# A change to a kernel

A Trainium2 kernel in raw Bass. Each change is traced through the code before it is run; then its result is given, and at the end why.

## The inputs

From the reference program:

~~~python
D_MODEL = 1024
BATCH = 1
SEQ = 128
DEPTH = 2
DEC_BATCH = 1
DEC_SEQ = 256
PAST_LEN = 128
GRID_W = 64
N_BRANCH = 4
BRANCH_W = D_MODEL // 4
POOL_GROUPS = 4
POOL_GC = BRANCH_W // POOL_GROUPS
POOL_WINDOWS = (2, 4, 8, 16)
DA_HEADS = 4
DA_HD = BRANCH_W // DA_HEADS
DA_D = DA_HD // 2
FT_GROUPS = 4
FT_GC = BRANCH_W // FT_GROUPS
MLA_HEADS = 4
MLA_NOPE = 64
MLA_ROPE = 32
MLA_V = 64
MLA_QK = MLA_NOPE + MLA_ROPE
Q_LORA = 192
KV_LORA = 128
FFN_HIDDEN = 2816
CONV_W = 3
ROPE_BASE = 10000.0
EPS = 1e-6
Q_BLOCK = 128
GATE_COLS = N_BRANCH * D_MODEL
POOL_COLS = BRANCH_W
DA_COLS = 3 * DA_HEADS * DA_HD
FT_COLS = BRANCH_W
MLA_COLS = Q_LORA + KV_LORA + MLA_ROPE
IN_COLS = GATE_COLS + POOL_COLS + DA_COLS + FT_COLS + MLA_COLS
IN_SPLITS = [GATE_COLS, GATE_COLS + POOL_COLS, GATE_COLS + POOL_COLS + DA_COLS,
             GATE_COLS + POOL_COLS + DA_COLS + FT_COLS]
kernel_name = 'hybrid_diffusion_prefix_trunk_step'
~~~

The reference program's inputs, by name, type and shape:

~~~text
x_prompt: float32 [1, 128, 1024]
x_sample: float32 [1, 256, 1024]
c: float32 [1, 1024]
c_ctx: float32 [1024]
cache_diff_k: float32 [1, 2, 128, 4, 64]
cache_diff_v: float32 [1, 2, 128, 4, 64]
cache_mla_ckv: float32 [1, 2, 128, 128]
cache_mla_krope: float32 [1, 2, 128, 32]
w_ada: float32 [2, 1024, 6144]
b_ada: float32 [2, 6144]
g_norm1: float32 [2, 1024]
g_norm2: float32 [2, 1024]
w_in: float32 [2, 1024, 5728]
pool_w: float32 [2, 4, 64, 64]
pool_scale: float32 [2, 256]
diff_qnorm: float32 [2, 32]
diff_knorm: float32 [2, 32]
diff_lambda: float32 [2, 4, 32]
diff_subln: float32 [2, 64]
mla_qa_norm: float32 [2, 192]
w_uq: float32 [2, 192, 384]
mla_kv_norm: float32 [2, 128]
w_ukv: float32 [2, 128, 512]
mla_qnorm: float32 [2, 96]
mla_knorm: float32 [2, 96]
w_branch: float32 [2, 4, 256, 1024]
w_out: float32 [2, 1024, 1024]
w_up: float32 [2, 1024, 5632]
conv_w: float32 [2, 3, 5632]
conv_b: float32 [2, 5632]
w_down: float32 [2, 2816, 1024]
~~~

## The kernel

This version passes the check below. Parts that the changes do not touch are left out, as marked.

~~~python
import math
from contextlib import ExitStack
import concourse.bass as bass
from concourse import mybir
F32 = mybir.dt.float32
F32R = mybir.dt.float32r
ACT = mybir.ActivationFunctionType
ALU = mybir.AluOpType
AX = mybir.AxisListType.X
P = 128
D = 1024
KD = D // P
DEPTH = 2
CTX, LAT, PAST = 128, 256, 128
L0 = CTX
TOK = CTX + LAT
GRID_W = 64
HEADS = 4
HD = 64
DAD = 32
QKW = 96
NOPE, ROPE, VW = 64, 32, 64
QL, KVL = 192, 128
FFN = 2816
FB = FFN // P
EPS = 1e-6
WINDOWS = (2, 4, 8, 16)
UNIT = KD * P
SLOTS = 4
U_MIX, U_GATE, U_BR, U_OUT, U_UP, U_DN = 13, 32, 8, 8, 2 * FB, 3 * KD
# ... lines 31 to 36 left out
SKIP = 7
ADA = 48
HEAD = 16
# ... lines 40 to 59 stand in the diff
SINGLE = (16, 17)
UQ_BANK, UK_BANK = (3, 2, 6, 7), (2, 6, 7, 4)
FOURIER_BANK, POOL_BANK = (5, 2, 6), (3, 7)
STEPS = 24
MIX = ["xa0", "xa1", "q0", "q1", "k0", "k1", "xc0", "xc1", "v0", "v1", "cq", "ckv", "cqr"]
PJ = {n: i for i, n in enumerate(("xa0", "xa1", "xc0", "xc1", "q0", "q1", "k0", "k1", "cq", "ckv", "cqr"))}
SPLIT_ORDER = (0, 1, 4, 5, 2, 3, 6, 7)
SQUARES = 5
# ... lines 68 to 70 left out
SUM_BANK = (4, 3)
GATED = 4
MERGED_AT = [BRANCH.index((d, 3)) + 1 for d in range(KD)]
HEAD_PARAMS = 8 + 8 + ADA
PCOL, _n = {}, 0
for _name, _w in (("g1", 8), ("g2", 8), ("b_ada", ADA), ("conv_w", 3 * 2 * FB), ("conv_b", 2 * FB),
# ... lines 77 to 80 left out
    PCOL[_name] = (_n, _n + _w)
    _n += _w
PW = _n
SQUARED = ("q0", "q1", "k0", "k1", "cq", "ckv", "cqr")
CCOL = {n: (i * P, (i + 1) * P) for i, n in enumerate(("ones", "ident", "ones32", "ones64"))}
# ... lines 86 to 88 left out
CCOL["spread"] = (10 * P, 11 * P)
CW = 11 * P
# ... lines 91 to 94 left out
HALF_C, HALF_L = CTX // 2 + 1, LAT // 2 + 1
HALVES = HALF_C + HALF_L
TF_L = TF_C + 2 * HALF_C
# ... lines 98 to 104 stand in the diff
    return slice(h % 2 * NOPE, h % 2 * NOPE + NOPE)
class Links:
    def __init__(self, eng, sem):
        self.eng, self.sem, self.n = eng, sem, 0
    def __call__(self, ins):
        self.n += 1
# ... lines 111 to 117 stand in the diff
        def tile(name, width, offset, dt=F32, parts=P):
            offset = -(-offset // 32) * 32
            return nc.alloc_sbuf_tensor_at(name, [parts, width], dt, offset=offset), offset + 4 * width
        def sem(name):
            return ctx.enter_context(nc.semaphore(name))
        def blocks(t, width=TOK):
            return t[:, :].rearrange("p (k t) -> p k t", t=width)
        o = nc.sbuf_base
# ... lines 126 to 131 stand in the diff
            wlo.append(tile(f"w_lo{s}", UNIT, o, F32R)[0])
            t, o = tile(f"w_raw{s}", UNIT, o)
            raw.append(t)
            t, o = tile(f"w_hi{s}", UNIT, o, F32R)
            whi.append(t)
        ada, ada_at = [], o
        for s in range(2):
            t, o = tile(f"ada{s}", UNIT, o)
            ada.append(t)
        par, o = tile("params", PW, o)
        cn, o = tile("consts", CW, o)
        ca, o = tile("cached", HC, o)
        wide_t, o = tile("wide", KD * TOK, o)
        mod_t, o = tile("mod", ADA * 2, o)
        sc1_t, o = tile("scale1", 2 * KD, o)
        sc2_t, o = tile("scale2", 2 * KD, o)
        cond_t, o = tile("cond", 2 * KD, o)
# ... lines 149 to 154 stand in the diff
        tc, o = tile("time_consts", TW, tail)
        wa_t, o = tile("window_a", 2 * PADDED, o)
        wb_t, o = tile("window_b", 2 * PADDED, o)
# ... lines 158 to 177 left out
        rt_t, rt_end = tile("rope_tmp", 2 * LAT, nc.sbuf_usable_end - 4 * 2 * LAT - 32)
        assert o <= rt_end - 4 * 2 * LAT and rt_end <= nc.sbuf_usable_end, (o, nc.sbuf_usable_end)
        brh_t, o = tile("branch_hi", 6 * TOK, att, F32R)
        brl_t, _ = tile("branch_lo", 8 * TOK, first_at, F32R)
        mhi_t, o = tile("merged_hi", KD * TOK, o, F32R)
        mlo_t, o = tile("merged_lo", KD * TOK, o, F32R)
        ms_t, ms_end = tile("merge_sum", 4 * TOK, val_at)
        assert ms_end <= att
# ... lines 186 to 193 stand in the diff
        start_raw, start_hi, start_lo = [], [], []
        o, free = top, []
        for end in (rs_at, val_at):
# ... lines 197 to 204 left out
        start_ada_buf = [tile("start_ada0", 2 * UNIT, ada_at)[0]]
        o = rt_end - 4 * 2 * LAT - 4 * 2 * UNIT * (START_ADA - 1)
        assert o >= val_at
        for n in range(1, START_ADA):
            t, o = tile(f"start_ada{n}", 2 * UNIT, o)
            start_ada_buf.append(t)
        assert o <= rt_end - 4 * 2 * LAT
        late = blocks(late_t)
        x, ahi, alo, wide = blocks(x_t), blocks(ahi_t), blocks(alo_t), blocks(wide_t)
        mhi, mlo, br, pj = blocks(mhi_t), blocks(mlo_t), blocks(br_t), blocks(pj_t)
        brl, brh = blocks(brl_t), blocks(brh_t)
        ghi, glo = blocks(ghi_t), blocks(glo_t)
        qm, km, kmp = blocks(qm_t), blocks(km_t), blocks(kmp_t, PAST)
# ... lines 218 to 224 stand in the diff
        branch_hi = [brh[:, SPLIT_ORDER.index(b)] if b < 6 else ahi[:, b] for b in range(8)]
        branch_bank = [BRANCH_BANK[BRANCH.index((d, n))] for d in range(KD) for n in range(4)]
        ftmp = ft_t[:, :].rearrange("p (a n t) -> p a n t", a=2, n=4)
        gates = [blocks(gate_a)[:, g] if g < PREP_GATES else blocks(gate_b)[:, g - PREP_GATES]
                 for g in range(U_GATE)]
        rs = blocks(rs_t, TOK + PAST)
# ... lines 231 to 235 left out
        zz, fa = blocks(z_t), blocks(fa_t, 4 * P)
        win_a, win_b, counts = blocks(wa_t, PADDED), blocks(wb_t, PADDED), blocks(tc[:, 0:2 * TOK])
# ... lines 238 to 243 left out
        def pc(name, a=0, b=None, p0=0, p1=P):
            lo, hi = PCOL[name]
            return par[p0:p1, lo + a:(hi if b is None else lo + b)]
        def cc(name, p0=0, p1=P, a=0, b=None):
            lo, hi = CCOL[name]
            return cn[p0:p1, lo + a:(hi if b is None else lo + b)]
        def strip(g):
            return slice(32 * g, 32 * g + 32)
        def head_sums():
            return cn[:, CCOL["ones32"][0]:CCOL["ones32"][1]:4]
        def head_spread(g):
            return cn[strip(g), CCOL["spread"][0]:CCOL["spread"][1]]
        def row_spread(g):
            return cn[strip(g), CCOL["ident"][0] + 32 * g:CCOL["ident"][0] + 32 * g + 1].to_broadcast([32, QKW])
        bank = [ctx.enter_context(nc.psum_tensor(f"bank{i}", [P, 512], F32)) for i in range(8)]
        RANGES = ((0, CTX, 0), (L0, TOK, 1))
        TILES = (0, L0, L0 + P)
        raw_loaded = [sem(f"raw_loaded{s}") for s in range(SLOTS)]
# ... lines 262 to 267 stand in the diff
        start_w_hi, start_w_lo, start_shift = sem("start_w_hi"), sem("start_w_lo"), sem("start_shift")
        start_read = sem("start_read")
# ... lines 270 to 275 left out
        hi_ready, lo_ready, unit_done, ada_done = sem("hi_ready"), sem("lo_ready"), sem("unit_done"), sem("ada_done")
# ... lines 277 to 280 left out
        mod_read = sem("mod_read")
# ... lines 282 to 304 left out
        FROM = 1
        block = ctx.enter_context(nc.Block())
        @block.sync
        def _(sp):
            def load_ada(n):
                c = RING[n]
                sp.wait_ge(ada_done, max(RING[n - 2] + 1, HEAD) if n >= 2 else HEAD)
                sp.dma_start(ada[n % 2][:, :], ada_w[c - HEAD:c - HEAD + 1, :, :].rearrange("a p n -> (a p) n")).then_inc(ada_loaded[n % 2], 16)
            def load_norm_ada(l, n):
                c = NORM_ADA[l] + n
                sp.dma_start(norm_ada[n][:, :], ada_w[c - HEAD:c - HEAD + 1, :, :].rearrange("a p n -> (a p) n")
# ... lines 316 to 323 stand in the diff
            for h in range(2):
                c0, c1 = h * KD // 2 * TOK, (h + 1) * KD // 2 * TOK
                sp.dma_start(x_t[:, c0:c1], x_in[:, c0:c1]).then_inc(x_loaded[h], 16)
            sp.dma_start(par[:, 0:HEAD_PARAMS], params[0:1, :, 0:HEAD_PARAMS].rearrange("a p n -> (a p) n")
                         ).then_inc(head_par_loaded, 16)
            for j in range(KD):
                if j >= START_ADA:
                    sp.wait_ge(ada_done, 2 * (j - START_ADA + 1))
                sp.dma_start(start_ada_buf[j % START_ADA][:, :], start_ada[j:j + 1, :, :].rearrange("a p n -> (a p) n")
                             ).then_inc(start_ada_loaded[j % START_ADA], 16)
                sp.dma_start(start_raw[j][:, :], start_w[j:j + 1, :, :].rearrange("a p n -> (a p) n")
                             ).then_inc(start_w_loaded[j], 16)
            for l in range(DEPTH):
                def load_unit(u, i=0):
                    n = l * UNITS + i * SLOTS + u - SKIP
                    if n >= SLOTS:
                        sp.wait_ge(unit_done, FROM + SKIP + n - SLOTS + 1)
                    sp.dma_start(raw[n % SLOTS][:, :],
                                 stream[n:n + 1, :, :].rearrange("a p n -> (a p) n")
                                 ).then_inc(raw_loaded[n % SLOTS], 16)
                def load_params(c0, c1, done):
                    sp.dma_start(par[:, c0:c1], params[l:l + 1, :, c0:c1].rearrange("a p n -> (a p) n")).then_inc(done, 16)
# ... lines 346 to 348 left out
                load_params(HEAD_PARAMS, PW, par_loaded)
                sp.dma_start(ca[:, :], caches[l:l + 1, :, :].rearrange("a p n -> (a p) n")).then_inc(par_loaded, 16)
# ... lines 351 to 361 stand in the diff
                    load_unit(u)
                    if l == 0 and u - SLOTS in MIX_ADA:
                        load_ada(ring)
                        load_ada(ring + 1)
                        ring += 2
                last = RING.index(ATTN_ADA[l]) + sum(ADA_STEP[l]) + ADA_TAIL[l]
                for i in range(STEPS):
                    for _ in range(ADA_STEP[l][i]):
                        if ring < last:
                            load_ada(ring)
                            ring += 1
# ... lines 373 to 375 left out
                sp.wait_ge(gated_ready, FROM + (l + 1) * KD * 4)
                for n in range(4):
                    load_norm_ada(l, n)
                for u in range(O0 + SLOTS, P0 + SLOTS):
                    load_unit(u)
# ... lines 381 to 395 stand in the diff
                                     ).then_inc(head_par_loaded, 16)
                if l < DEPTH - 1:
                    for n, u in enumerate(range(D0 + SLOTS, UNITS + SLOTS)):
                        load_unit(u)
                        if n == 1:
# ... lines 401 to 410 stand in the diff
            for k0, k1 in ((0, 6), (6, 7), (7, 8)):
                sp.wait_ge(x2_ready, FROM + (DEPTH - 1) * KD + k1)
                sp.dma_start(y_out[:, k0 * TOK:k1 * TOK], x_t[:, k0 * TOK:k1 * TOK]).then_inc(y_stored, 16)
            sp.wait_ge(y_stored, 48)
            sp.wait_ge(stored, 16 * 4 * DEPTH)
        @block.gpsimd
        def _(pool):
            nc.gpsimd.memset(small[:, 0:1], EPS).then_inc(eps_ready, 1)
            own = Links(pool, pool_own)
            for l in range(DEPTH):
                def sum_squares(n):
                    at = (l * 2 + n - 1) * SQUARES
                    pool.wait_ge(sq_ready, at + 2)
                    own(nc.gpsimd.tensor_tensor(wide[:, 0:2, :], wide[:, 0:2, :], wide[:, 2:4, :], ALU.add))
                    pool.wait_ge(sq_ready, at + 3)
                    own(nc.gpsimd.tensor_tensor(wide[:, 4, :], wide[:, 4, :], wide[:, 5, :], ALU.add))
                    own.wait(1)
                    own(nc.gpsimd.tensor_tensor(wide[:, 0, :], wide[:, 0, :], wide[:, 1, :], ALU.add))
                    own.wait()
                    nc.gpsimd.tensor_tensor(wide[:, 0, :], wide[:, 0, :], wide[:, 4, :], ALU.add).then_inc(sq_summed, 1)
                if l > 0:
                    sum_squares(0)
                G, pieces = nc.gpsimd, ((PAD, 0, CTX), (2 * PAD + CTX, L0, LAT))
# ... lines 434 to 460 left out
                pool.dma_start(k_out[l:l + 1, :, :].rearrange("a p n -> (a p) n").rearrange("p (b t) -> p b t", t=CTX),
                               pj[:, PJ["k0"]:PJ["k1"] + 1, 0:CTX]).then_inc(stored, 16)
# ... lines 463 to 483 left out
                for d in range(KD):
# ... lines 485 to 490 left out
                    nc.gpsimd.tensor_tensor(msum[:, d % 4, :], g[:, 0, :], g[:, 1, :], ALU.add).then_inc(merged_ready, 1)
                sum_squares(1)
        @block.scalar
        def _(act):
# ... lines 495 to 510 left out
            for l in range(DEPTH):
# ... lines 512 to 530 left out
                def norm(n):
# ... lines 532 to 536 left out
                    if n == 0 and l > 0:
                        act.wait_ge(shift_ready, l)
# ... lines 539 to 553 left out
                for u in range(U_MIX):
# ... lines 555 to 563 left out
                    if name in PJ:
                        rows = QKW if name == "cqr" else P
                        b = u if u < (3 if l else SKIP) else u % 2
                        A(pj[0:rows, PJ[name], :], bank[b][0:rows, 0:TOK], ACT.Copy).then_inc(mix_out, 1)
# ... lines 568 to 571 left out
                    if name in SQUARED:
                        i, rows = SQUARED.index(name), NOPE if name == "cqr" else P
                        act.wait_ge(mix_out, l * U_MIX + u + 1)
                        A(wide[0:rows, i, :], pj[0:rows, PJ[name], :], ACT.Square).then_inc(psq, 1)
# ... lines 576 to 698 left out
                for i in range(FB // 2):
                    for j in range(2):
# ... lines 701 to 705 left out
                        act.wait_ge(mlp_lo, FROM + l * FB + i * 2 + j)
# ... lines 707 to 732 left out
        def _(dve):
# ... lines 734 to 737 left out
            V.tensor_scalar(condx, condx, 1.0, None, ALU.add).then_inc(setup, 1)
# ... lines 739 to 741 left out
            V.tensor_tensor(conds[:, :, 0:2], condx, cond_t[:, :].rearrange("p (k c) -> p k c", c=2), ALU.mult).then_inc(cond_ready, 1)
            for s in (unit_done, x1_ready, x2_ready, av_done, av_out, turned_out, mla_roped, da_roped, gated_ready,
                      mod_read):
# ... lines 745 to 747 left out
            turned_mod = blocks(rt_t, STRIP)
            for h in range(2):
                dve.wait_ge(x_loaded[h], 16)
                xs = x[:, 4 * h + 2:4 * h + 4, :]
                V.tensor_tensor(wide[:, 4 * h + 2:4 * h + 4, :], xs, xs, ALU.mult).then_inc(start_sq_dve, 1)
                dve.wait_ge(start_sq_dve, h + 1)
                dve.wait_ge(start_sq_act, h + 1)
                V.tensor_tensor(wide[:, 4 * h:4 * h + 2, :], wide[:, 4 * h:4 * h + 2, :], wide[:, 4 * h + 2:4 * h + 4, :],
                                ALU.add).then_inc(start_sq_sum, 1)
            own = Links(dve, dve_own)
            for l in range(DEPTH):
# ... lines 759 to 765 left out
                def modulation(at, q):
                    b, c0 = mod_bank(at, q)
                    k0, t0 = 8 * CHUNK[q], LAT if q == 4 else 0
# ... lines 769 to 782 stand in the diff
                    own.wait()
                    own(V.scalar_tensor_tensor(out, mod[:, k0:k0 + KD, :], 1.0,
                                               pc(gain).unsqueeze(2).to_broadcast([P, KD, 2]), ALU.add, ALU.mult))
                def norm(n):
                    scale, shift = (sc1, mod[:, 0:8, :]) if n == 0 else (sc2, mod[:, 24:32, :])
                    own.wait()
                    dve.wait_ge(rstd_ready, l * 2 + n + 1)
                    for k in range(KD + 1):
                        if k < KD:
                            for a, b, c in RANGES:
# ... lines 793 to 800 stand in the diff
                                ins = V.scalar_tensor_tensor(alo[:, k - 1, a:b], wide[:, k - 1, a:b], shift[:, k - 1, c:c + 1],
                                                             ahi[:, k - 1, a:b].bitcast(F32), ALU.add, ALU.subtract)
# ... lines 803 to 807 left out
                def start_norm(j):
                    c0 = j * 2 * STRIP
                    turned_block = rt_t[:, c0:c0 + 2 * STRIP].rearrange("p (b c) -> p b c", c=STRIP)
                    dve.wait_ge(ada_done, 2 * (j + 1))
# ... lines 812 to 815 left out
                    else:
                        turn.then_inc(mod_read, 2)
                        dve.wait_ge(mod_read, FROM + 2)
                    V.tensor_tensor(mod[:, j:2 * KD:KD, :], turned_block[:, :, 0:2],
                                    pc("b_ada", 0, 2 * KD)[:, j:2 * KD:KD].unsqueeze(2).to_broadcast([P, 2, 2]), ALU.add
                                    ).then_inc(start_shift, 1)
                    dve.wait_ge(start_shift, j + 1)
                    own(V.scalar_tensor_tensor(sc1[:, j:j + 1, :], mod[:, KD + j:KD + j + 1, :], 1.0,
                                               pc("g1", j, j + 1).unsqueeze(2).to_broadcast([P, 1, 2]), ALU.add, ALU.mult))
                    own.wait()
                    dve.wait_ge(rstd_ready, 1)
                    for a, b, c in RANGES:
                        ins = V.scalar_tensor_tensor(wide[:, j, a:b], x[:, j, a:b], sc1[:, j, c:c + 1], rsn[:, a:b],
                                                     ALU.mult, ALU.mult)
# ... lines 830 to 832 left out
                    for a, b, c in RANGES:
                        ins = V.scalar_tensor_tensor(alo[:, j, a:b], wide[:, j, a:b], mod[:, j, c:c + 1],
                                                     ahi[:, j, a:b].bitcast(F32), ALU.add, ALU.subtract)
                    ins.then_inc(norm_lo, 1)
                if l == 0:
                    dve.wait_ge(head_par_loaded, 16)
                    for j in range(KD):
                        start_norm(j)
# ... lines 841 to 848 stand in the diff
                    dve.wait_ge(par_loaded, 32 * l + 32)
                    own(V.tensor_tensor(lp, lam[:, :, 0, :], lam[:, :, 1, :], ALU.mult))
# ... lines 851 to 856 left out
                    own(V.tensor_tensor(GSUB, pc("subln"), pc("one_minus_init"), ALU.mult))
                for u in range(1 if l else SKIP + 1, U_MIX):
# ... lines 859 to 861 left out
                    if u == U_MIX - 2:
                        for i, (name, gain) in enumerate((("q0", "qn"), ("q1", "qn"), ("k0", "kn"), ("k1", "kn"))):
                            dve.wait_ge(da_spread, l * 4 + i + 1)
                            r = pj[:, PJ[name], :]
                            V.scalar_tensor_tensor(r, r, pc(gain), bank[2 + i][:, 0:TOK], ALU.mult, ALU.mult).then_inc(da_normed, 1)
                    if u == U_MIX - 1:
                        for i, (n0, n1) in enumerate((("q0", "q1"), ("k0", "k1"))):
# ... lines 869 to 877 left out
                            V.tensor_tensor(xs, xs, tmp, ALU.add).then_inc(da_roped, 1)
# ... lines 879 to 908 left out
                for h in range(HEADS):
                    dve.wait_ge(uq_spread, l * HEADS + h + 1)
                    V.scalar_tensor_tensor(qm[0:QKW, h, :], qm[0:QKW, h, :], pc("mqn", p1=QKW), bank[UQ_BANK[h]][0:QKW, 0:TOK],
                                           ALU.mult, ALU.mult).then_inc(uq_normed, 1)
                split(G0 + 6)
                def rope(i):
# ... lines 915 to 927 left out
                    V.tensor_tensor(xs, xs, tmp, ALU.add).then_inc(mla_roped, 1)
                split(G0 + 7)
                for h in range(HEADS):
                    dve.wait_ge(uk_spread, l * HEADS + h + 1)
                    V.scalar_tensor_tensor(km[0:QKW, h, :], km[0:QKW, h, :], pc("mkn", p1=QKW), bank[UK_BANK[h]][0:QKW, 0:TOK],
                                           ALU.mult, ALU.mult).then_inc(uk_normed, 1)
                dve.wait_ge(ukrs, (l + 1) * 2)
                V.scalar_tensor_tensor(kmp_t[0:QKW, :], kmp_t[0:QKW, :], pc("mkn", p1=QKW),
                                       rs_t[0:QKW, 4 * TOK:4 * TOK + 512], ALU.mult, ALU.mult).then_inc(uk_normed, 1)
# ... lines 937 to 949 left out
                def maxima(i):
# ... lines 951 to 957 left out
                    V.tensor_scalar(small[:, c + 2:c + 2 + maps], small[:, c:c + maps],
                                    -(DAD if i < 12 else QKW) ** -0.5, None, ALU.mult).then_inc(nm_ready, 1)
                for i in range(STEPS):
# ... lines 961 to 979 left out
                    if maps == 2:
                        own(V.tensor_tensor(ri[:, 1:2], ri[:, 1:2], NEGLAM, ALU.mult))
                        own(V.tensor_scalar(a0, a0, ri[:, 0:1], None, ALU.mult))
                        own.wait()
                        V.scalar_tensor_tensor(a0, exps[:, i % 2, 1, 0:n], ri[:, 1:2], a0, ALU.mult, ALU.add).then_inc(probs_ready, 1)
                    else:
                        V.tensor_scalar(a0, a0, ri[:, 0:1], None, ALU.mult).then_inc(probs_ready, 1)
                    if i == 18:
                        dve.wait_ge(av_out, FROM + l * 6 + 3)
                        for b in range(2):
                            dve.wait_ge(subrs, l * 2 + b + 1)
                            r = br[:, 2 + b, :]
# ... lines 992 to 1000 stand in the diff
                    dve.wait_ge(mrg_hi, l * KD + d + 1)
                    V.scalar_tensor_tensor(mlo[:, d, :], msum[:, d % 4, :], 0.5, mhi[:, d, :].bitcast(F32),
                                           ALU.mult, ALU.subtract).then_inc(mrg_lo, 1)
                for d, n in BRANCH:
# ... lines 1005 to 1014 left out
                    V.scalar_tensor_tensor(gated[d % GATED][:, n, :], gates[n * KD + d], 1.0,
                                           bank[branch_bank[4 * d + n]][:, 0:TOK],
                                           ALU.add, ALU.mult).then_inc(gated_ready, 1)
# ... lines 1018 to 1042 left out
                for i in range(FB // 2):
                    for j in range(2):
                        u = P0 + 2 * j
                        p = l * FB + i * 2 + j
                        f = ftmp[:, j]
                        split(u + 3, i)
                        for m in range(2):
# ... lines 1050 to 1052 left out
                            before, behind = pc("conv_w", col, col + 1), pc("conv_w", 4 * FB + col, 4 * FB + col + 1)
                            for a, e, _ in RANGES:
                                own(V.scalar_tensor_tensor(f[:, m, a + 1:e], b[:, a:e - 1], before, f[:, m, a + 1:e],
                                                           ALU.mult, ALU.add))
                            own.wait()
                            for a, e, _ in RANGES:
                                ins = V.scalar_tensor_tensor(f[:, m, a:e - 1], b[:, a + 1:e], behind, f[:, m, a:e - 1],
                                                             ALU.mult, ALU.add)
                            ins.then_inc((conv_g, conv_v)[m], 1)
                        dve.wait_ge(mlp_tanh, p + 1)
                        own(V.scalar_tensor_tensor(f[:, 2, :], f[:, 2, :], 1.0, f[:, 0, :], ALU.add, ALU.mult))
                        own.wait()
                        dve.wait_ge(conv_v, FROM + p + 2)
                        V.scalar_tensor_tensor(f[:, 3, :], f[:, 2, :], 0.5, f[:, 1, :], ALU.mult, ALU.mult).then_inc(mlp_full, 1)
                        split(u + 4, i)
# ... lines 1068 to 1088 stand in the diff
            T = nc.tensor
            def modulate(w, c):
                at, q, k = ADA_ORDER[c]
                b, c0 = mod_bank(at, q)
                n = 2 * P
                for strip in range(4):
                    p0 = STRIP * strip
                    ins = T.matmul(bank[b][p0:p0 + STRIP, c0:c0 + n], conds[:, k, :], w[:, strip * n:(strip + 1) * n],
                                   start=k == 0, stop=k == KD - 1)
                ins.then_inc(ada_done, 1)
            def ring_ada(c0, c1):
# ... lines 1100 to 1120 stand in the diff
                    n = l * UNITS + i * SLOTS + u - SKIP
                    pe.wait_ge(hi_ready, n + 1)
                    pe.wait_ge(lo_ready, n + 1)
                def dense(out, u, ws, hi, lo, first=True, last=True):
                    s = (l * UNITS + u - SKIP) % SLOTS
                    n = len(ws)
                    for k, w in enumerate(ws):
# ... lines 1128 to 1133 left out
                def group(u, banks, hi, lo, wait, lag=0):
                    half = KD // 2
                    outs = [bank[b][:, 0:TOK] for b in banks]
                    for k in range(KD):
# ... lines 1138 to 1144 left out
                        at = k - lag
# ... lines 1146 to 1150 left out
                def square_sums(n):
                    out, at = bank[SUM_BANK[n]][:, 0:TOK], (l * 2 + n - 1) * SQUARES
                    pe.wait_ge(sq_summed, l * 2 + n)
                    T.matmul(out, cc("ones"), wide[:, 0, :], start=True, stop=False)
                    pe.wait_ge(sq_ready, at + SQUARES - 1)
                    T.matmul(out, cc("ones"), wide[:, KD - 2, :], start=False, stop=False)
                    pe.wait_ge(sq_ready, at + SQUARES)
# ... lines 1158 to 1166 left out
                def start_modulate(j):
# ... lines 1168 to 1177 left out
                    ins.then_inc(ada_done, 2)
# ... lines 1179 to 1221 left out
                for u in range(3 if l else SKIP, U_MIX):
                    if MIX[u] == "v0":
                        values(u)
                    elif MIX[u] in PJ:
# ... lines 1226 to 1239 left out
                    if l == 0 and MIX[u] != "v1" and u + (MIX[u] == "v0") in MIX_ADA:
                        c = HEAD + 2 * MIX_ADA.index(u + (MIX[u] == "v0"))
                        ring_ada(c, c + 2)
                def gate(g):
                    u = G0 + g
                    unit_ready(u)
                    if g < 2:
                        pe.wait_ge(mix_out, (l + 1) * U_MIX - 1 + g)
                    else:
# ... lines 1249 to 1255 stand in the diff
                T.matmul(bank[6][:, 0:TOK], cc("ones", 0, NOPE), wide[0:NOPE, 6, :], start=False, stop=True).then_inc(pss, 1)
                gate(1)
# ... lines 1258 to 1342 left out
                def pair_scores(i):
# ... lines 1344 to 1347 left out
                    rows = [slice(r * DAD, (r + 1) * DAD) for r in range(4)]
# ... lines 1349 to 1462 left out
                for i in range(U_UP // SLOTS - 1):
                    for j in range(SLOTS):
# ... lines 1465 to 1472 stand in the diff
                        for q in range(3):
                            u = D0 + 3 * d + q
                            unit_ready(u, i * 3)
                            k0 = q * KD
                            n = min(KD, FB - k0)
# ... lines 1478 to 1487 stand in the diff
    cn = np.zeros((P, CW), f)
    def put(name, a):
        cn[:a.shape[0], CCOL[name][0]:CCOL[name][0] + a.shape[1]] = a
    put("ident", np.eye(P))
    put("ones", np.ones((P, P)))
    put("spread", np.kron(np.ones((4, 1)), np.kron(np.eye(4), np.eye(8)[:, 0:1] * np.ones((1, 32)))))
# ... lines 1494 to 1500 left out
    t = np.arange(LAT)
    for name, fn in (("cos", np.cos), ("sin", np.sin)):
        rows = fn((t // GRID_W).astype(f)[None, :] * inv[:, None])
        cols = fn((t % GRID_W).astype(f)[None, :] * inv[:, None])
        s = -1 if name == "sin" else 1
        put(name, np.tile(np.concatenate([s * rows, rows, s * cols, cols]), (4, 1)))
    tc = np.zeros((P, TW), f)
    for n_tok, t0, f0 in ((CTX, 0, TF_C), (LAT, L0, TF_L)):
        tt = np.arange(n_tok)
        tiles = n_tok // P
        for g, w in enumerate(WINDOWS):
# ... lines 1512 to 1515 left out
        for q, m in enumerate((np.cos(ang) * s, -np.sin(ang) * s)):
# ... lines 1517 to 1520 left out
    return cn, tc
def kernel(**inputs):
# ... lines 1523 to 1526 left out
    f = np.float32
    def units(a, n):
# ... lines 1529 to 1535 stand in the diff
        wi = w["w_in"][l]
        g, base = wi[:, :4 * D], 4 * D
        xa, qkv, xc, ml = np.split(wi[:, base:], [256, 256 + 768, 256 + 768 + 256], axis=1)
        last = np.zeros((D, P), f)
# ... lines 1540 to 1542 left out
        s = stream[l * UNITS:(l + 1) * UNITS]
        s[0:G0] = units(mix, U_MIX)
        v = MIX.index("v0")
        s[v:v + 2] = mix[:, v * P:(v + 2) * P].reshape(2, KD // 2, P, 2 * P).transpose(0, 2, 1, 3).reshape(2, P, UNIT)
        s[G0:B0] = units(g, U_GATE)
        s[B0:O0] = units(w["w_branch"][l].reshape(D, D), KD)
        s[O0:P0] = units(w["w_out"][l], KD)
        up = units(w["w_up"][l], 2 * FB)
        s[P0:D0:2], s[P0 + 1:D0:2] = up[:FB], up[FB:]
        dn = w["w_down"][l].reshape(FB, P, KD, P).transpose(2, 1, 0, 3)
        for q in range(3):
            part = dn[:, :, q * KD:(q + 1) * KD]
            s[D0 + q::3, :, 0:part.shape[2] * P] = part.reshape(KD, P, -1)
        m = w["w_ada"][l].reshape(KD, P, 6, 8, 4, STRIP).transpose(2, 0, 1, 4, 3, 5).reshape(6, KD, P, UNIT)
        for c, (at, q, k) in enumerate(ADA_ORDER):
            if at == l:
                ada[c] = m[CHUNK[q], k]
# ... lines 1560 to 1564 left out
        put("b_ada", w["b_ada"][l].reshape(ADA, P).T)
        put("conv_w", w["conv_w"][l].reshape(3, 2, FB, P).transpose(3, 0, 2, 1).reshape(P, -1))
        put("conv_b", w["conv_b"][l].reshape(2, FB, P).transpose(2, 1, 0).reshape(P, -1))
        put("pool_scale", w["pool_scale"][l].reshape(2, P).T)
# ... lines 1569 to 1574 left out
        put("lam", np.broadcast_to(w["diff_lambda"][l].reshape(1, -1), (P, 4 * DAD)))
# ... lines 1576 to 1583 left out
        for b in range(2):
            for q in range(2):
                c = PCOL["pool_w"][0] + b * P + q * HD
                par[l, q * HD:(q + 1) * HD, c:c + HD] = w["pool_w"][l][2 * b + q]
        cache[l, :, 0:256] = w["cache_diff_k"][0, l].reshape(PAST, 2, P).transpose(2, 1, 0).reshape(P, 256)
# ... lines 1589 to 1594 stand in the diff
    x_in = np.zeros((P, KD, TOK), f)
    x_in[:, :, 0:CTX] = w["x_prompt"][0].reshape(CTX, KD, P).transpose(2, 1, 0)
    x_in[:, :, L0:] = w["x_sample"][0].reshape(LAT, KD, P).transpose(2, 1, 0)
# ... lines 1598 to 1604 stand in the diff
    nc = bacc.Bacc("TRN2", target_bir_lowering=False, num_devices=1)
    args = {k: nc.dram_tensor(k, v.shape, F32, kind="ExternalInput").ap() for k, v in arrays.items()}
    args |= {k: nc.dram_tensor(k, v, F32, kind="ExternalOutput").ap() for k, v in outs.items()}
    program(nc, **args)
    got = run_bass_kernel_spmd(nc, [arrays], core_ids=[0]).results[0]
    y = np.asarray(got["y_out"]).reshape(P, KD, TOK)
    y_prompt = y[:, :, 0:CTX].transpose(2, 1, 0).reshape(1, CTX, D)
    y_sample = y[:, :, L0:].transpose(2, 1, 0).reshape(1, LAT, D)
    k = np.asarray(got["k_out"]).reshape(DEPTH, P, 2, CTX).transpose(0, 3, 2, 1).reshape(1, DEPTH, CTX, HEADS, HD)
    v = np.asarray(got["v_out"]).reshape(1, DEPTH, CTX, HEADS, HD)
    ckv = np.asarray(got["ckv_out"]).transpose(0, 2, 1).reshape(1, DEPTH, CTX, KVL)
    kr = np.asarray(got["krope_out"]).transpose(0, 2, 1).reshape(1, DEPTH, CTX, ROPE)
    return tuple(np.ascontiguousarray(a) for a in (y_prompt, y_sample, k, v, ckv, kr))
~~~

## The check

Each version is built for the chip and then run in the instruction-level simulator with its race detector on. The run must end, and the outputs must be finite and agree with the reference within bounds. A version can fail by a data race, a semaphore race, a deadlock, NaN or inf, wrong values, a read of memory that it has not written, or a refusal by the build. The simulator fills memory that was never written with NaN and refuses most reads of bytes that still belong to an earlier tile. The race detector takes semaphore waits and drains, with what follows from them, as order. Queue order serves between TensorE's matmuls and transposes, except in the row-tile case below; on another engine it does not order a compute instruction's write after an earlier compute instruction's read, whatever the distance. It also counts as data races, when nothing orders them, two engines on one PSUM bank and 32-partition quadrant, reads included; two matmuls from different row tiles of one tiling mode into one bank and quadrant; and two Pool instructions in which different Q7 cores both read or both write the same 16 partitions, the cores being counted from each operand's start partition. A wait on an engine's compute instruction covers its earlier compute instructions. Most reads of SBUF or PSUM bytes last written under another tensor's name are refused, padding included.

## Change 1, to the kernel above

~~~diff
--- before.py
+++ after.py
@@ -40,20 +40,23 @@
 START_ADA = 6
 WARM = 11
 CHUNK = (1, 0, 2, 3, 4, 5)
-ADA_ORDER = ([(0, q, k) for q in range(6) for k in range(KD)]
-             + [(1, 0, k) for k in range(KD)]
-             + [(1, q, k) for q in (1, 2) for k in range(4)]
-             + [(1, q, k) for q in (1, 2) for k in range(4, KD)]
-             + [(1, q, k) for q in range(3, 6) for k in range(KD)])
+ADA_ORDER = [(0, q, k) for q in range(6) for k in range(KD)] + [(1, q, k) for q in range(3, 6) for k in range(KD)]
 ADA_AT = {unit: c for c, unit in enumerate(ADA_ORDER)}
-ATTN_ADA = (HEAD + KD, 72)
+READ_AT = {pair: n for n, pair in enumerate([(0, q) for q in range(6)] + [(1, q) for q in range(3, 6)])}
+ATTN_ADA = (HEAD + KD, 56)
 MIX_ADA = (7, 9, 10, 12)
-NORM_ADA = (40, 88)
-UP_ADA, DOWN_ADA, HOLE_ADA = 48, 56, 64
-RING = [*range(16, 40), *range(48, 64), *range(72, 88)]
-ADA_STEP = ([0] * 12 + [2, 0, 2, 2, 0, 2, 0, 2, 0, 2, 2, 2],) * 2
+NORM_ADA = (40, 64)
+HOLE_ADA = 48
+RING = [*range(16, 40), *range(56, 64)]
+ADA_STEP = ([0] * 12 + [2, 0, 2, 2, 0, 2, 0, 2, 0, 2, 2, 2], [0] * 12 + [2, 0, 2, 0, 2, 0, 2, 0, 0, 0, 0, 0])
 ADA_TAIL = (0, 0)
-MOD_STEP = {18: 3}
+MOD_STEP = ({18: 3}, {})
+ROWS = [(q, e) for q in range(3) for e in range(KD)]
+ROW_OPS = 2 * len(ROWS)
+UP_ROWS = 2 * (FB // 2)
+DOWN_ROWS = [UP_ROWS + n for n in (4, 8, 11, 14, 17, 20, 23, 26)]
+HOLE_LOW = 3
+ROW_LOADS = (0, 1, 3, 5, 7, 9, 11, 13, 14, 16, 18, 20)
 STRIP = 32
 PREP_GATES = 8
 SCORE_BANK = (2, 3, 6, 7)
@@ -98,7 +101,7 @@
 TW = TF_L + 2 * 2 * HALF_L
 HC = 2 * PAST + HEADS * HD + PAST + PAST
 def mod_bank(layer, q):
-    return (6, 0) if (layer, q) == (1, 2) else (7, 2 * P * (q % 2))
+    return 7, 2 * P * (q % 2)
 def score_bank(i, m):
     return SCORE_BANK[2 * (i % 2) + m] if i < 12 else SCORE_BANK[i % 2 if i not in SINGLE else 0]
 def half(h):
@@ -111,7 +114,7 @@
         return ins.then_inc(self.sem, 1)
     def wait(self, but=0):
         self.eng.wait_ge(self.sem, self.n - but)
-def program(nc, stream, start_w, ada_w, start_ada, params, caches, consts, time_consts, x_in, cond,
+def program(nc, stream, start_w, ada_w, ada_rows, start_ada, params, caches, consts, time_consts, x_in, cond,
             y_out, k_out, v_out, ckv_out, krope_out):
     ctx = ExitStack()
     with ctx:
@@ -126,6 +129,7 @@
         x_t, o = tile("x", KD * TOK, o)
         ahi_t, o = tile("act_hi", KD * TOK, o, F32R)
         late_t, _ = tile("gated_late", KD * TOK, o)
+        alo_at = -(-o // 32) * 32
         alo_t, o = tile("act_lo", KD * TOK, o, F32R)
         raw, whi, wlo = [], [], []
         for s in range(SLOTS):
@@ -149,6 +153,7 @@
         conds_t, o = tile("cond_silu", STRIP * KD, o)
         condx_t, o = tile("cond_raw", 2 * KD, o)
         sm, o = tile("small", 24, o)
+        bias_t, o = tile("bias_next", KD * 3, o)
         top = o
         gate_a, o = tile("gates_a", PREP_GATES * TOK, top)
         tail = o
@@ -186,8 +191,11 @@
         assert o <= nc.sbuf_usable_end, (o, nc.sbuf_usable_end)
         ghi_t, o = tile("mlp_hi", FB * TOK, top, F32R)
         glo_t, o = tile("mlp_lo", FB * TOK, o, F32R)
-        heada_t, heada_end = tile("ada_head_a", 8 * UNIT, o)
-        assert heada_end <= rt_end - 4 * 2 * LAT
+        heada_t, heada_end = tile("ada_head_a", (KD - HOLE_LOW) * UNIT, o)
+        headb_t, _ = tile("ada_head_b", HOLE_LOW * UNIT, alo_at)
+        spread_t, spread_end = tile("cond_spread", 2 * D, heada_end)
+        prod_t, prod_end = tile("row_products", D, spread_end)
+        assert prod_end <= rt_end - 4 * 2 * LAT
         norm_ada = [tile(f"ada_norm{n}", UNIT, top + 4 * UNIT * a)[0] for n, a in enumerate((0, 1, 2, 3, 4, 5, 8, 9))]
         ft_t, o = tile("mlp_tmp", 2 * 4 * TOK, o)
         assert o <= nc.sbuf_usable_end, (o, nc.sbuf_usable_end)
@@ -218,7 +226,9 @@
         val, vm = blocks(val_t, HEADS * HD), blocks(vm_t, HEADS * VW)
         conds = blocks(conds_t, STRIP)
         condx = condx_t[:, :].rearrange("p (k c) -> p k c", c=2)
-        heada = blocks(heada_t, UNIT)
+        heada, headb, spread = blocks(heada_t, UNIT), blocks(headb_t, UNIT), blocks(spread_t, D)
+        hole = [headb[:, n] for n in range(HOLE_LOW)] + [heada[:, n] for n in range(KD - HOLE_LOW)]
+        cond_rows = nc.dram_tensor("cond_rows", (2, KD, P), F32, kind="Internal").ap()
         mod, sc1, sc2 = blocks(mod_t, 2), blocks(sc1_t, 2), blocks(sc2_t, 2)
         gated = [wide[:, 0:4, :], wide[:, 4:8, :], late[:, 0:4, :], late[:, 4:8, :]]
         msum = blocks(ms_t)
@@ -262,6 +272,8 @@
         ada_loaded = [sem(f"ada_loaded{s}") for s in range(2)]
         norm_ada_loaded = [sem(f"norm_ada_loaded{n}") for n in range(2)]
         hole_ada_loaded = [sem(f"hole_ada_loaded{n}") for n in range(2)]
+        rows_loaded = [sem(f"rows_loaded{n}") for n in range(2)]
+        rows_read, spread_stored, spread_loaded = sem("rows_read"), sem("spread_stored"), sem("spread_loaded")
         shift_ready, gate2_ready = sem("shift_ready"), sem("gate2_ready")
         start_ada_loaded = [sem(f"start_ada_loaded{n}") for n in range(START_ADA)]
         start_w_loaded = [sem(f"start_w_loaded{j}") for j in range(KD)]
@@ -316,8 +328,12 @@
                              ).then_inc(norm_ada_loaded[n // 4], 16)
             def load_hole_ada(n):
                 c = HOLE_ADA + n
-                sp.dma_start(heada[:, n], ada_w[c - HEAD:c - HEAD + 1, :, :].rearrange("a p n -> (a p) n")
+                sp.dma_start(hole[n], ada_w[c - HEAD:c - HEAD + 1, :, :].rearrange("a p n -> (a p) n")
                              ).then_inc(hole_ada_loaded[n // 4], 16)
+            def load_rows(b):
+                if b >= 2:
+                    sp.wait_ge(rows_read, 2 * (b - 1))
+                sp.dma_start(ada[b % 2][:, :], ada_rows[b:b + 1, :, :].rearrange("a p n -> (a p) n")).then_inc(rows_loaded[b % 2], 16)
             ring = 0
             sp.dma_start(cond_t[:, :], cond).then_inc(cond_loaded, 16)
             sp.dma_start(cn[:, 0:P], consts[:, 0:P]).then_inc(ones_loaded, 16)
@@ -351,11 +367,16 @@
                 if l == 0:
                     sp.dma_start(cn[:, P:CW], consts[:, P:CW]).then_inc(consts_loaded, 16)
                 sp.wait_ge(x2_ready, FROM + l * KD)
+                if l > 0:
+                    sp.wait_ge(rows_read, ROW_OPS)
                 load_ada(ring)
                 load_ada(ring + 1)
                 ring += 2
                 if l == 0:
                     sp.wait_ge(unit_done, FROM + SKIP)
+                    with nc.allow_non_contiguous_dma(reason="2048 numbers, once"):
+                        for t in range(2):
+                            sp.dma_start(cond_rows[t, :, :].rearrange("k p -> p k"), conds[:, :, t]).then_inc(spread_stored, 16)
                 sp.dma_start(tc[:, :], time_consts).then_inc(tc_loaded, 16)
                 first_step = G0 + PREP_GATES
                 for u in range(SLOTS if l else SKIP + SLOTS, first_step + SLOTS):
@@ -381,15 +402,18 @@
                     if u - O0 - SLOTS in (1, 2, 3, 4):
                         load_norm_ada(l, u - O0 - 1)
                 if l < DEPTH - 1:
-                    load_ada(ring)
-                    load_ada(ring + 1)
-                    ring += 2
+                    sp.wait_ge(ada_done, RING[ring - 1] + 1)
+                    load_rows(0)
+                    load_rows(1)
+                    sp.wait_ge(spread_stored, 32)
+                    sp.dma_start(spread_t[:, :], cond_rows.rearrange("t k p -> (t k p)").unsqueeze(0).to_broadcast([P, 2 * D])
+                                 ).then_inc(spread_loaded, 16)
+                    sp.dma_start(bias_t[:, :], params[l + 1, :, PCOL["b_ada"][0]:PCOL["b_ada"][0] + 3 * KD]).then_inc(spread_loaded, 16)
                 for i in range(U_UP // SLOTS):
                     for j in range(SLOTS):
                         load_unit(P0 + SLOTS + j, i)
-                    if l < DEPTH - 1 and 2 <= i < 2 + KD:
-                        load_ada(ring)
-                        ring += 1
+                    if l < DEPTH - 1 and i >= 1:
+                        load_rows(i + 1)
                     if l < DEPTH - 1 and i == 1:
                         sp.wait_ge(gate2_ready, l + 1)
                         sp.dma_start(par[:, 0:HEAD_PARAMS], params[l + 1:l + 2, :, 0:HEAD_PARAMS].rearrange("a p n -> (a p) n")
@@ -401,10 +425,8 @@
                             sp.wait_ge(mlp_lo, FROM + 1 + (l + 1) * FB)
                         if 2 <= n < 2 + KD:
                             load_hole_ada(n - 2)
-                        if n in (5, 11, 17):
-                            load_ada(ring)
-                            load_ada(ring + 1)
-                            ring += 2
+                        if n in ROW_LOADS:
+                            load_rows(UP_ROWS // 2 + 1 + ROW_LOADS.index(n))
                 else:
                     for u in range(D0 + SLOTS, UNITS):
                         load_unit(u)
@@ -769,14 +791,33 @@
                     dve.wait_ge(ada_done, ADA_AT[at, q, KD - 1] + 1)
                     own.wait()
                     V.transpose(rt_t[:, t0:t0 + KD * STRIP], bank[b][:, c0:c0 + KD * STRIP]).then_inc(mod_read, 1)
-                    dve.wait_ge(mod_read, FROM + 6 * at + q + 1)
+                    dve.wait_ge(mod_read, FROM + READ_AT[at, q] + 1)
                     ins = V.tensor_tensor(mod[:, k0:k0 + KD, :], turned_mod[:, t0 // STRIP:t0 // STRIP + KD, 0:2],
                                           pc("b_ada", k0, k0 + KD).unsqueeze(2).to_broadcast([P, KD, 2]), ALU.add)
+                    if q == 5:
+                        ins.then_inc(gate2_ready, 1)
+                    else:
+                        own(ins)
+                def row_products(o0, o1):
+                    for o in range(o0, o1):
+                        b, t = o // 2, o % 2
+                        q, e = ROWS[b]
+                        if o == 0:
+                            dve.wait_ge(spread_loaded, 32)
+                        if t == 0:
+                            dve.wait_ge(rows_loaded[b % 2], 16 * (b // 2 + 1))
+                        at = 8 * CHUNK[q] + e
+                        if o > 0:
+                            dve.wait_ge(rows_read, o)
+                        V.scalar_tensor_tensor(prod_t[:, :], ada[b % 2][:, :], 1.0, spread[:, t, :], ALU.mult, ALU.mult,
+                                               accum_out=mod[:, at, t:t + 1]).then_inc(rows_read, 1)
+                def row_bias(q):
+                    k0 = 8 * CHUNK[q]
+                    dve.wait_ge(rows_read, 2 * KD * (q + 1))
+                    ins = V.tensor_tensor(mod[:, k0:k0 + KD, :], mod[:, k0:k0 + KD, :],
+                                          bias_t[:, k0:k0 + KD].unsqueeze(2).to_broadcast([P, KD, 2]), ALU.add)
                     if q == 1:
                         ins.then_inc(shift_ready, 1)
-                        dve.wait_ge(shift_ready, at)
-                    elif q == 5:
-                        ins.then_inc(gate2_ready, 1)
                     else:
                         own(ins)
                 def scales(out, k0, gain):
@@ -793,8 +834,8 @@
                                 ins = V.scalar_tensor_tensor(wide[:, k, a:b], x[:, k, a:b], scale[:, k, c:c + 1],
                                                              rsn[:, a:b], ALU.mult, ALU.mult)
                             ins.then_inc(norm_full, 1)
-                        if k == 0 and n == 0 and l > 0:
-                            modulation(l, 1)
+                        if k == 1 and n == 0 and l > 0:
+                            dve.wait_ge(ada_done, HOLE_ADA + HOLE_LOW)
                         if k >= 1:
                             dve.wait_ge(norm_hi, (l * 2 + n) * KD + k)
                             for a, b, c in RANGES:
@@ -841,8 +882,9 @@
                     for u in range(SKIP, SKIP + 3):
                         split(u)
                 else:
+                    dve.wait_ge(shift_ready, l)
                     norm(0)
-                    modulation(l, 2)
+                    modulation(l, 3)
                 def lambdas():
                     lam = pc("lam").rearrange("p (a b d) -> p a b d", a=2, b=2)
                     lp = lamp_t[:, :].rearrange("p (a d) -> p a d", a=2)
@@ -992,9 +1034,9 @@
                             V.scalar_tensor_tensor(r, r, GSUB, wide[:, 2 + b, :], ALU.mult, ALU.mult).then_inc(sub_out, 1)
                     if i in (12, 14):
                         rope(i // 2 - 4)
-                    if i in MOD_STEP:
+                    if i in MOD_STEP[l]:
                         dve.wait_ge(mla_roped, FROM + (l + 1) * 4)
-                        modulation(l, MOD_STEP[i])
+                        modulation(l, MOD_STEP[l][i])
                     split(G0 + PREP_GATES + i + 2)
                 split(B0 + 2)
                 def merged_low(d):
@@ -1068,21 +1110,30 @@
                         dve.wait_ge(mlp_hi, p + 1)
                         low(glo[:, i * 2 + j, :], f[:, 3, :],
                             ghi[:, i * 2 + j, :]).then_inc(mlp_lo, 1)
+                        if l < DEPTH - 1:
+                            row_products(i * 2 + j, i * 2 + j + 1)
                 if l < DEPTH - 1:
                     dve.wait_ge(head_par_loaded, 16 * l + 32)
-                    modulation(l + 1, 0)
+                    row_bias(0)
                     scales(sc1, 8, "g1")
                 dve.wait_ge(gate2_ready, l + 1)
+                rows = UP_ROWS
                 for d in range(KD):
                     for u in range(3 * d, 3 * d + 3):
                         if u + 3 < U_DN:
                             split(D0 + u + 3)
+                        if l < DEPTH - 1:
+                            more = DOWN_ROWS[d] if u == 3 * d + 2 else rows + 1
+                            row_products(rows, more)
+                            rows = more
                     if d == KD - 1 and l < DEPTH - 1:
                         split(UNITS)
                         split(UNITS + 1)
                     dve.wait_ge(unit_done, FROM + l * UNITS + D0 + 3 * d + 3)
                     residual(d, d % 4, 40, x2_ready)
                 if l < DEPTH - 1:
+                    row_bias(1)
+                    row_bias(2)
                     split(UNITS + 2)
         @block.tensor
         def _(pe):
@@ -1100,21 +1151,22 @@
                 for c in range(c0, c1):
                     at, q, k = ADA_ORDER[c]
                     n = RING.index(c)
-                    if k == 0 and (at, q) != (1, 2):
-                        pe.wait_ge(mod_read, FROM + 6 * at + q)
+                    if k == 0:
+                        pe.wait_ge(mod_read, FROM + READ_AT[at, q])
                     pe.wait_ge(ada_loaded[n % 2], 16 * (n // 2 + 1))
                     modulate(ada[n % 2], c)
             def norm_units(l):
-                pe.wait_ge(mod_read, FROM + 6 * l + 5)
+                pe.wait_ge(mod_read, FROM + READ_AT[l, 5])
                 for n in range(KD):
                     if n % 4 == 0:
                         pe.wait_ge(norm_ada_loaded[n // 4], 64 * (l + 1))
                     modulate(norm_ada[n], NORM_ADA[l] + n)
             def hole_units():
+                pe.wait_ge(mod_read, FROM + READ_AT[1, 3])
                 for n in range(KD):
                     if n % 4 == 0:
                         pe.wait_ge(hole_ada_loaded[n // 4], 64)
-                    modulate(heada[:, n], HOLE_ADA + n)
+                    modulate(hole[n], HOLE_ADA + n)
             pe.wait_ge(ones_loaded, 16)
             for l in range(DEPTH):
                 def unit_ready(u, i=0):
@@ -1249,7 +1301,7 @@
                         pe.wait_ge(gate_ready, l * U_GATE + g - 1)
                     dense(bank[u % 2][:, 0:TOK], u, range(KD), HI, LO).then_inc(unit_done, 1)
                 gate(0)
-                pe.wait_ge(mod_read, FROM + 6 * l + 3)
+                pe.wait_ge(mod_read, FROM + READ_AT[l, 3] + l)
                 pe.wait_ge(psq, l * 7 + 7)
                 T.matmul(bank[7][:, 0:TOK], cc("ones"), wide[:, 5, :], start=True, stop=True).then_inc(pss, 1)
                 T.matmul(bank[6][:, 0:TOK], cc("ones"), wide[:, 4, :], start=True, stop=False)
@@ -1465,8 +1517,6 @@
                         unit_ready(P0 + SLOTS + j, i)
                         pe.wait_ge((conv_g, conv_v)[j % 2], FROM + l * FB + i * 2 + 2 + j // 2)
                         dense(bank[j][:, 0:TOK], P0 + j, range(KD), HI, LO).then_inc(unit_done, 1)
-                    if l < DEPTH - 1 and i in (1, 3, 5, 7):
-                        ring_ada(UP_ADA + i - 1, UP_ADA + i + 1)
                 for i in range(2):
                     for d in range(4):
                         pe.wait_ge(x2_ready, FROM + l * KD + i * (d + 1))
@@ -1478,10 +1528,6 @@
                             pe.wait_ge(mlp_lo, FROM + 1 + l * FB + k0 + n)
                             dense(bank[d][:, 0:TOK], u, range(n), [ghi[:, k0 + k, :] for k in range(n)],
                                   [glo[:, k0 + k, :] for k in range(n)], first=q == 0, last=q == 2).then_inc(unit_done, 1)
-                        at = i * 4 + d
-                        if l < DEPTH - 1 and at in (1, 3, 5, 6):
-                            pair = DOWN_ADA + 2 * (1, 3, 5, 6).index(at)
-                            ring_ada(pair, pair + 2)
 def _constants():
     import numpy as np
     f = np.float32
@@ -1529,7 +1575,7 @@
         k = a.shape[0] // P
         return a.reshape(k, P, n, P).transpose(2, 1, 0, 3).reshape(n, P, k * P)
     stream = np.zeros((DEPTH * UNITS, P, UNIT), f)
-    ada = np.zeros((DEPTH * ADA, P, UNIT), f)
+    ada = np.zeros((len(ADA_ORDER), P, UNIT), f)
     par = np.zeros((DEPTH, P, PW), f)
     cache = np.zeros((DEPTH, P, HC), f)
     for l in range(DEPTH):
@@ -1589,6 +1635,8 @@
         cache[l, :, 256:512] = w["cache_diff_v"][0, l].reshape(PAST, 256)
         cache[l, :, 512:640] = w["cache_mla_ckv"][0, l].T
         cache[l, NOPE:QKW, 640:768] = w["cache_mla_krope"][0, l].T
+    m = w["w_ada"][1].reshape(D, 6, KD, P).transpose(1, 2, 3, 0)
+    ada_rows = np.stack([m[CHUNK[q], e] for q, e in ROWS])
     start_w = stream[0:SKIP].reshape(SKIP, P, KD, P).transpose(2, 1, 0, 3).reshape(KD, P, SKIP * P)
     start_ada = (w["w_ada"][0][:, 0:2 * D].reshape(KD, P, 2, KD, 4, STRIP).transpose(3, 1, 0, 4, 2, 5)
                  .reshape(KD, P, 2 * UNIT))
@@ -1598,7 +1646,7 @@
     cond = np.stack([w["c_ctx"].reshape(KD, P).T, w["c"][0].reshape(KD, P).T], axis=2).reshape(P, 2 * KD)
     cn, tc = _constants()
     arrays = {"stream": np.ascontiguousarray(stream[SKIP:]), "start_w": np.ascontiguousarray(start_w),
-              "ada_w": np.ascontiguousarray(ada[HEAD:]), "start_ada": np.ascontiguousarray(start_ada), "params": par, "caches": cache, "consts": cn, "time_consts": tc,
+              "ada_w": np.ascontiguousarray(ada[HEAD:]), "ada_rows": np.ascontiguousarray(ada_rows), "start_ada": np.ascontiguousarray(start_ada), "params": par, "caches": cache, "consts": cn, "time_consts": tc,
               "x_in": x_in.reshape(P, KD * TOK), "cond": np.ascontiguousarray(cond)}
     outs = {"y_out": (P, KD * TOK), "k_out": (DEPTH, P, 2 * CTX), "v_out": (DEPTH, CTX, 256),
             "ckv_out": (DEPTH, KVL, CTX), "krope_out": (DEPTH, ROPE, CTX)}
~~~

### Trace

1. The hunks in order.
 - Constants: `ADA_ORDER` falls from 96 to 72 units. Layer 1 keeps q=3..5 on the PE; q=0..2 become 24 row blocks with 48 DVE operations.
 - `mod_bank` is always bank 7. `program` gains `ada_rows`. New tiles: `bias_t`, `headb_t` over `act_lo`, `spread_t`, `prod_t`; `heada_t` shrinks to 5 units. `cond_rows` is a DRAM scratch.
 - New semaphores: `rows_loaded`, `rows_read`, `spread_stored`, `spread_loaded`.
 - SP: `load_rows`, the `cond_rows` stores, the broadcast and bias loads, and ring loads removed from up and down.
 - DVE: `row_products`, `row_bias`, a wait inside `norm`, and `modulation(l, 3)` at the head of layer 1.
 - PE: waits go through `READ_AT`, and up/down ring units are removed. The host builds `ada_rows`.

2. Space. The old head took 8·4096 = 32768 B. The new parts take 5·4096 + 8192 + 4096 = 32768 B, so the assert against `rope_tmp` sees the same length. `bias_t` adds 96 B below `top`, a small growth. `headb_t` is 3·1024 floats, and `act_lo` is 8·384 = 3072 floats: equal, from the same aligned start.

3. Counting of `ada_done`. `start_modulate` gives 16. Ring units 16..39 and norm units 40..47 reach 48. Hole units 48..55 are (1,3,k), ring 56..63 are (1,4,k), norm 64..71 are (1,5,k). The increments follow c. For layer 0, RING.index(24)=8 and the step sum of 16 give `last`=24. For layer 1, index 24 and sum 8 give 32. `ada_loaded[0]` for n=24 expects 16·13, after 12 earlier loads. The counts agree.

4. Counting of `mod_read`. The start leaves FROM+2, layer 0 q=2..5 brings FROM+6, and (1,3) brings FROM+7. `hole_units` waits FROM+6, so bank 7 was read for (0,5). The q=4 units of layer 1 wait FROM+7. The sum into bank 7 waits `FROM + READ_AT[l, 3] + l`, which is FROM+3 in layer 0 and FROM+7 in layer 1; the second covers the moved `modulation(1, 3)` transpose. A PE write against a DVE read in one bank and quadrant is a collision, as the Trainium skill's page on PSUM states, and this wait separates them. The hidden calls for q=4 and q=5 are not guessed at.

5. Could the row products use wrong numbers? `m` is [6, KD, P, D], and the block `m[CHUNK[q], e]` has output features on partitions and input index k·128+p along the row. `cond_rows[t]` is stored from `conds[:, :, t]` as k, p, and the broadcast flattens t, k, p, so `spread[:, t, :]` has the same order. Any scale inside `conds` or `w["w_ada"]` is shared with the matmul path. `mod[:, 8*CHUNK[q]+e, t]` is, for q=1, the place that `norm` reads, and for q=0 the place that `scales(sc1, 8, "g1")` reads. `bias_t` holds b_ada columns 0..23 of layer 1, and q=0..2 use chunks 1, 0, 2, all below 24. The sum rests on `accum_out` adding; the printed lines do not show it.

6. Scratch order. SP reads `conds` after `unit_done` FROM+7, which the PE reaches after using `conds`. The broadcast waits `spread_stored` 32, the full count of two DMAs. The DVE waits `spread_loaded` 32 before operation 0. The stores have 4-byte runs and stand under the allowance; slow but legal.

7. Does `spread_t` overwrite live bytes? It starts at top+88064. Before it, SP's `load_unit(P0+3)` waits for unit P0-1, so every output-projection read of `merged_hi` and `merged_lo` is over, and with it their producers. The doubtful tenant is `rsn`, read by `norm(1)` after this load. Its placement is left out, yet the `norm_ada` offsets skip units 6 and 7, and the start-buffer gaps treat `rs_at` as preceding `val_at`; both hint at an address low in the region. No printed line makes it overlap.

8. The ring buffers. `load_rows(0)` and `(1)` follow `ada_done` ≥ RING[23]+1 = 40, so both `ada` buffers have been read. Row b≥2 waits `rows_read` 2(b-1), meaning row b-2 is consumed. One load per `rows_loaded` semaphore is in flight, and the DVE waits 16·(b//2+1). Layer 1 ring loads wait `rows_read` 48.

9. Up phase as a cycle? SP trip i (1..10) loads row i+1 after `rows_read` 2i. DVE trip i-1 produces that and needs units only up to P0+6 of trip i-1, loaded in SP trip i-1. For i=1: row 2 after 2 operations. i=5: row 6 after 10. i=10: row 11 after 20. DVE trip 10 reads row 10. After it `rows_read` is 22.

10. Down phase. Relative operations done before u are 0,1,2,4,5,6,8,9,10,11,12,... and 25 before u=23. `load_rows(12+idx)` needs 2·idx relative. The split at u needs SP trip n=u-1. Entry idx 2 at n=3: before u=5 six are done, four needed. idx 7 at n=13: before u=15 seventeen, fourteen needed. idx 11 at n=20: before u=22 twenty-four, twenty-two needed.
 The reverse direction: row 12 is first needed at u=2 and loaded after unit D0; row 16 at u=8, after unit D0+7; row 19 at u=14, after unit D0+13; row 23 at u=22, after unit D0+20. Those units need splits and residuals already behind the DVE. The last DVE count is 48. No cycle.

11. Hole units in `act_lo`. SP loads them from n=2, after the `mlp_lo` wait, which follows every up matmul reading `act_lo` and every DVE use of `mlp_tmp`. In layer 1 the first `alo` write is at k=1, and just before it stands `dve.wait_ge(ada_done, HOLE_ADA + HOLE_LOW)` = 51: units 48, 49, 50 are finished. Might the PE reach `hole_units` only after `norm_lo`? The old `modulation(l, 1)` at k=0 waited 68, inside the hole units of the old numbering, so the unchanged call lies before that point.

12. `mod` hazards. Operation 0 overwrites chunk 1, last read for `sc1` and covered by `own.wait()`. Chunk 0 is overwritten from operation 16, long after `norm_lo`. Chunk 2 falls in the down phase, after the x1 residuals that feed `norm(1)`. Each operation waits the previous `rows_read`, which orders `prod_t`. `row_bias(0)` waits 16, `(1)` 32, `(2)` 48. `scales` begins with `own.wait()`. `shift_ready` becomes 1 at `row_bias(1)`, awaited by ACT inside its `norm(0)`, before it reads the shift, and by DVE before `norm(0)`. The removed `shift_ready` wait in `modulation` is replaced by that one. `head_par_loaded` guards g1.

13. Weighing. No printed line gives a race, a cycle or a wrong index. The riskiest new access is the hole data in `act_lo`, closed by the `ada_done` 51 wait before the first `alo` write. What stays open is the hidden placement of `rsn` and the meaning of `accum_out`. The forecast is a pass.

Verdict before the run: it passes the check (chance of passing: 79 in 100).

### Result

The version passed the check. It also gave the right result on a Trainium2 chip.

## Why change 1 passed

A near version failed with a data race:

~~~text
RaceCondition: Single-core race (core 0)
WRITE(row_products_107) without proper synchronization with prior op WRITE(row_products_107) which is DVE instruction #739, but this WRITE is only synchronized with DVE instructions through #736.
[cut]
~~~

From that version to this one:

~~~diff
--- before.py
+++ after.py
@@ -808,4 +808,6 @@
                             dve.wait_ge(rows_loaded[b % 2], 16 * (b // 2 + 1))
                         at = 8 * CHUNK[q] + e
+                        if o > 0:
+                            dve.wait_ge(rows_read, o)
                         V.scalar_tensor_tensor(prod_t[:, :], ada[b % 2][:, :], 1.0, spread[:, t, :], ALU.mult, ALU.mult,
                                                accum_out=mod[:, at, t:t + 1]).then_inc(rows_read, 1)
~~~

The easiest place to break is the DVE scratch tensor. All 48 row operations write the same `prod_t[:, :]`, and nothing reads it; only `accum_out=mod[:, at, t:t + 1]` goes to separate columns. In the up phase the `own.wait()` calls of the next trip also stand between neighbouring operations, after later DVE instructions. In the down phase only `split` is printed between the operations of one block of three units, and at some units two operations follow each other directly. The loads' waits do not order neighbouring operations. `rows_loaded` is waited for only when `t == 0`. For `b >= 2` its load follows `rows_read` 2(b-1), so it proves the operations of row b-2 and earlier complete, not those of row b-1, and nothing for the second operation of a row.

The line that keeps it right is `dve.wait_ge(rows_read, o)`. Each operation adds 1, so before operation o the value o means that operations 0 to o-1 have all finished.

The near version lacks exactly that wait. Its message names `row_products_107`, the name given to `prod_t`, as a write against a write: the prior op is DVE instruction #739, and the DVE is known complete only through #736. The later operation is not numbered; the pair is likely two neighbouring row operations of the down phase.

The deciding rule, that DVE queue order does not order these two writes, comes from the message. The Trainium skill's VectorE page says the DRAIN is no fence for a same-engine read-after-write. The near version on a chip: not run.

The trace in hindsight. The forecast was right. Step 12 decided it: "Each operation waits the previous `rows_read`, which orders `prod_t`." The recount agrees: 72 units, 32768 B, 22 + 26 = 48 row operations, `mod_read` at FROM+7, and the layer 1 wait at 51.

Step 13 ranked the `act_lo` reuse as riskiest, while the near version broke at `prod_t`, already closed in step 12. Step 7 rested on the left-out placement of `rsn`, step 5 on `accum_out` adding, and steps 4 and 11 on hidden calls. The passing run settles these for the check, and the right result on the chip supports them there.

To carry over. When a change adds a run of DVE instructions that share one throwaway output, check that each waits for the completion of the one before, since the race detector reports the unread scratch writes too and the loads' semaphores may cover only operations further back.
